# A change to a kernel

A Trainium2 kernel in raw Bass. Each change is traced through the code before it is run; then its result is given, and at the end why.

## The inputs

From the reference program:

~~~python
D_MODEL = 2048
BATCH = 1
SEQ = 256
DEPTH = 2
DEC_BATCH = 8
DEC_SEQ = 4
PAST_LEN = 1024
PAGE_SIZE = 128
D_A = D_MODEL // 2
A_GROUPS = 8
A_CHUNK = 128
B_HEADS = 8
B_HEAD_DIM = (D_MODEL // 2) // B_HEADS
D_B = B_HEADS * B_HEAD_DIM
MOBA_BLOCK = 256
MOBA_TOPK = 3
Q_BLOCK = 128
D_C = D_MODEL
CONV_W = 31
N_AB = (DEPTH + 1) // 2
N_CONV = DEPTH // 2
EPS = 1e-6
NEG = -1e30
kernel_name = 'hybrid_chunkmlp_moba_conformer_decode_step'
_drawn_inputs = setup_inputs
def setup_inputs(seed: int = 0) -> dict:
    key = jax.random.key(seed)
    ks = jax.random.split(key, 32)
    f = jnp.float32
    n_pages = PAST_LEN // PAGE_SIZE
    n_phys = (DEC_BATCH * n_pages * 5) // 4
    nrm = lambda k, s, sc: jax.random.normal(k, s, f) * sc
    d_ab_in = 3 * D_A + 4 * D_B
    perm = jax.random.permutation(ks[5], n_phys)[:DEC_BATCH * n_pages]
    return {
        'x_prompt': nrm(ks[0], (BATCH, SEQ, D_MODEL), 1.0),
        'x_sample': nrm(ks[1], (DEC_BATCH, DEC_SEQ, D_MODEL), 1.0),
        'cache_b_k': nrm(ks[2], (N_AB, n_phys, PAGE_SIZE, B_HEADS, B_HEAD_DIM), 1.0),
        'cache_b_v': nrm(ks[3], (N_AB, n_phys, PAGE_SIZE, B_HEADS, B_HEAD_DIM), 1.0),
        'state_c_conv': nrm(ks[4], (N_CONV, DEC_BATCH, CONV_W - 1, D_C), 0.5),
        'page_table': perm.reshape(DEC_BATCH, n_pages).astype(jnp.int32),
        'c_prompt': nrm(ks[6], (BATCH, D_MODEL), 1.0),
        'c_sample': nrm(ks[7], (DEC_BATCH, D_MODEL), 1.0),
        'ada_w': nrm(ks[8], (DEPTH, D_MODEL, 3 * D_MODEL), 0.5 * D_MODEL ** -0.5),
        'ada_b': nrm(ks[9], (DEPTH, 3 * D_MODEL), 0.01),
        'norm_g': 1.0 + nrm(ks[10], (DEPTH, D_MODEL), 0.05),
        'ab_w_in': nrm(ks[11], (N_AB, D_MODEL, d_ab_in), D_MODEL ** -0.5),
        'a_ln_g': 1.0 + nrm(ks[12], (N_AB, D_A), 0.05),
        'a_ln_b': nrm(ks[13], (N_AB, D_A), 0.05),
        'a_ws': nrm(ks[14], (N_AB, A_GROUPS, A_CHUNK, A_CHUNK), A_CHUNK ** -0.5),
        'a_bs': 1.0 + nrm(ks[15], (N_AB, A_GROUPS, A_CHUNK), 0.1),
        'ab_w_out': nrm(ks[16], (N_AB, D_A + D_B, D_MODEL), (D_A + D_B) ** -0.5),
        'c_w_in': nrm(ks[17], (N_CONV, D_MODEL, 3 * D_C), D_MODEL ** -0.5),
        'c_conv_w': nrm(ks[18], (N_CONV, CONV_W, D_C), CONV_W ** -0.5),
        'c_conv_b': nrm(ks[19], (N_CONV, D_C), 0.01),
        'c_ln_g': 1.0 + nrm(ks[20], (N_CONV, D_C), 0.05),
        'c_ln_b': nrm(ks[21], (N_CONV, D_C), 0.05),
        'c_w_out': nrm(ks[22], (N_CONV, D_C, D_MODEL), D_C ** -0.5),
        'final_norm_g': 1.0 + nrm(ks[23], (D_MODEL,), 0.05),
    }
def setup_inputs(seed=0):
    import zlib
    import numpy as np
    out = dict(_drawn_inputs(seed))
    spreads = {}
    factors = {'ada_b': 3.653, 'a_bs': 5.728, 'c_conv_b': 8.0, 'c_ln_g': 8.0, 'c_ln_b': 8.0}
    for name, (base, spread) in spreads.items():
        noise = np.random.default_rng([zlib.crc32(name.encode()), seed]).standard_normal(out[name].shape)
        drawn = base * np.exp(spread * noise) if base else spread * noise
        out[name] = __import__('jax').numpy.asarray(drawn.astype(out[name].dtype))
    for name, factor in factors.items():
        out[name] = (out[name] * factor).astype(out[name].dtype)
    return out
~~~

## The kernel

This version passes the check below. Parts that the changes do not touch are left out, as marked.

~~~python
from contextlib import ExitStack
import concourse.bass as bass
from concourse import mybir
F32 = mybir.dt.float32
F32R = mybir.dt.float32r
I32 = mybir.dt.int32
ACT = mybir.ActivationFunctionType
ALU = mybir.AluOpType
AX = mybir.AxisListType
P = 128
D = 2048
KC = D // P
SEQ = 256
NS, DS = 8, 4
SR0 = SEQ
R = SEQ + NS * DS
HEADS, HD = 8, 128
# ... lines 18 to 29 left out
SLOPES = [2.0 ** (-8.0 * (h + 1) / HEADS) for h in range(HEADS)]
# ... lines 31 to 38 left out
EXPOS = HALO + DS
def trunk(nc, x_prompt, x_sample, cache_k, cache_v, state_conv, page_table, c_prompt, c_sample, ada_w, ada_b,
# ... lines 41 to 59 left out
    with ExitStack() as ctx:
        def sb(name, shape, dt=F32):
            return ctx.enter_context(nc.sbuf_tensor(name, shape, dt))
        def sem(name):
            return ctx.enter_context(nc.semaphore(name))
# ... lines 65 to 71 stand in the diff
        WLO = sb("WLO", [P, 4, 4, 256], F32R)
        XR = sb("XR", [P, 4, 2048])
        CT = sb("CT", [P, KC, 32])
        ADA = sb("ADA", [P, 48, NC9])
        VT = sb("VT", [P, 208])
        IDENT = sb("IDENT", [P, P])
# ... lines 78 to 81 left out
        PS = ctx.enter_context(nc.psum_tensor("PS", [P, 8, 512], F32))
        ACC = [0, 1, 2, 3]
        M0, M1, M2, M3 = 4, 5, 6, 7
# ... lines 85 to 92 left out
        def A(lo, n, parts=P):
            return ACTS[0:parts, lo:lo + n]
# ... lines 95 to 121 left out
        VROW = [A(6912, DA), A(7936, DA)]
        KROW = [A(9216, DA), A(10240, DA), A(14208, DA, 32)]
        VNEW = A(4608, DA, 32)
        PMASK = A(13824, 384)
        PP = [A(14208, 384), A(14592, 384)]
# ... lines 127 to 133 stand in the diff
        MROW = A(10880, P, 4)
        MFOLD = KSM[0:4, 0:32]
        ALB = A(11008, BLOCK).rearrange("p (h c) -> p h c", h=4)
        SROW = [A(at, 4 * 288).rearrange("p (h c) -> p h c", h=4) for at in (3456, 13824)]
        ZT = A(14976, 2 * R).rearrange("p (c r) -> p c r", r=R)
        ZBS = A(15552, 256).rearrange("p (h r) -> p h r", h=HEADS)
# ... lines 140 to 154 left out
        Z = XR[:].rearrange("p a n -> p (a n)")[:, 0:KC * R].rearrange("p (c r) -> p c r", r=R)
# ... lines 156 to 166 left out
        g_wld, g_w4, g_av, g_avst, g_ln, g_mean, g_vn, g_vca, g_vcd, g_mr = (sem(n) for n in (
# ... lines 168 to 176 left out
        x_rdy = [sem(f"x_rdy{c}") for c in range(4)]
        x_used = [sem(f"x_used{c}") for c in range(4)]
# ... lines 179 to 187 left out
        s_ps, s_pe1, s_pn, s_pt, s_pc, s_po, s_pf = (sem("pa_scores"), sem("pa_exp"), sem("pa_norm"), sem("pa_turned"),
# ... lines 189 to 192 left out
        kt_tr, ks_free, ks_head = sem("k_blocks_turned"), sem("k_scores_read"), sem("k_head_done")
        s_bdz, s_qr, s_bdf = sem("q_spread_zeroed"), sem("q_replicated"), sem("q_spread_filled")
# ... lines 195 to 197 left out
        s_max, s_exp, s_ptt, s_ptc = sem("sm_max"), sem("sm_exp"), sem("probs_turned"), sem("probs_saved")
# ... lines 199 to 223 left out
        def link(eng, who, ins):
            chain_n[who] += 1
            ins.then_inc(chain_sem[who], 1)
            eng.wait_ge(chain_sem[who], chain_n[who])
# ... lines 228 to 231 left out
        def store(eng, dst, src):
            eng.dma_start(dst, src).then_inc(s_out, 16)
# ... lines 234 to 253 left out
        def lo(eng, i):
            c = i % 4
            eng.wait_ge(w_hi, i + 1)
            eng.tensor_tensor(WLO[:, c], WRAW[:, c], WHI[:, c].bitcast(F32), ALU.subtract).then_inc(w_lo[c], 1)
# ... lines 258 to 267 left out
        def rest_part(pe, n, g, read=None):
            i, job, c, kk = 48 + n, 48 + n // 4, n % 4, g // 2
            if g == 0:
                if c == 0:
                    pe.wait_ge(acc_free, job - 1)
                pe.wait_ge(w_lo[i % 4], i // 4 + 1)
            last = product(pe, i, kk, g % 2, 4 * c + kk, bank_pair(job), c == 0 and kk == 0, c == 3 and kk == 3, read)
            if g == 7:
                last.then_inc(w_used, 1)
        def rest_chunk(pe, n):
            for g in range(8):
                rest_part(pe, n, g)
# ... lines 280 to 297 left out
        def split_lo4(eng, p):
            for c in range(4):
                lo(eng, 4 * p + c)
# ... lines 301 to 312 left out
        def need(x, c):
            return 32 * min(x, 16) + 64 * max(0, min(x, 32) - 16) + 32 * max(0, x - 32)
        def load_ada(sp, x, a, c):
            if x:
                sp.wait_ge(x_used[c], x)
            layer, col = (0, 512 * (a // 2 + 4 * (a % 2))) if a < 8 else (0, 512 * a) if a < 12 else (1, 512 * (a - 12))
            for half in range(2):
                k = 4 * c + 2 * half
                sp.dma_start(XR[:, c, half * 1024:(half + 1) * 1024].rearrange("p (k n) -> p k n", k=2),
                             ada_v[layer, :, k:k + 2, col:col + 512]).then_inc(x_rdy[c], 16)
# ... lines 323 to 325 left out
        def ada_sum(pe, x, a, bank, between=None):
            if a:
                pe.wait_ge(ada_done, a)
            for c in range(4):
                pe.wait_ge(x_rdy[c], need(x + 1, c))
                for kk in range(4):
                    last = pe.matmul(PS[32 * kk:32 * kk + 32, bank, :], CT[:, 4 * c + kk, :],
                                     XR[:, c, kk * 512:(kk + 1) * 512], start=c == 0, stop=c == 3)
                last.then_inc(x_used[c], 1)
                if between is not None:
                    between(c)
        def ada_copy(act, x, a, bank):
            act.wait_ge(x_used[3], x + 1)
# ... lines 339 to 341 left out
        def ada_turn(pe, a):
            pe.wait_ge(ada_cp, a + 1)
            for m in range(4):
                last = pe.transpose(PS[:, M1, m * P:(m + 1) * P], ADAS[:, m * P:(m + 1) * P], IDENT[:])
# ... lines 346 to 359 left out
        def add_gated(dve, used, parity, n, seq):
# ... lines 361 to 374 left out
            dve.sem_inc(acc_free, 1)
        def root(act, n):
            act.wait_ge(s_stat, n)
            act.activation(RB, RB, ACT.Sqrt).then_inc(s_root, 1)
# ... lines 379 to 381 left out
        def start_act(act):
# ... lines 383 to 388 left out
            at = 0
            for t, rows in ((norm_g.rearrange("l (k p) -> (l k) p", p=P), 32),
# ... lines 391 to 396 left out
                act.dma_start(VROWS1[at:at + rows, :], t).then_inc(s_vec, 16)
                at += rows
# ... lines 399 to 403 left out
            for t, rows in ((0, P), (1, P), (2, NS * DS)):
# ... lines 405 to 407 left out
                act.activation(XSQ[t], XROW[t], ACT.Square, accum_out=RT[0:rows, t:t + 1]).then_inc(x_sq, 1)
# ... lines 409 to 421 left out
        def x_turn(pe, k):
            if k >= 4:
                pe.wait_ge(xt_cp, k - 3)
            for t, rows in ((0, P), (1, P), (2, NS * DS)):
                last = pe.transpose(PS[:, ACC[k % 4], t * P:t * P + rows], XROW[t][:, k * P:(k + 1) * P],
                                    IDENT[0:rows, 0:rows])
            last.then_inc(xt_tr, 1)
        def start_pe(pe):
            pe.wait_ge(s_ident, 3)
            pe.wait_ge(s_silu, 1)
            for k in range(KC):
                last = pe.transpose(PS[:, M3, k * 32:(k + 1) * 32], CROW[:, k * P:(k + 1) * P], IDENT[0:32, 0:32])
# ... lines 434 to 445 left out
            pe.transpose(PS[:, M2, 0:112], VROWS1, IDENT[0:112, 0:112])
            pe.transpose(PS[:, M2, 112:208], VROWS2, IDENT[0:96, 0:96]).then_inc(s_setup_pe, 1)
# ... lines 448 to 452 left out
            pe.transpose(PS[:, M2, 0:P], ROWSEED, IDENT[:]).then_inc(s_setup_pe, 1)
            pe.wait_ge(x_diag, 1)
            for t, rows in ((0, P), (1, P), (2, NS * DS)):
                last = pe.matmul(PS[:, M3, t * P:t * P + rows], ONES[0:rows, :], DIAG[0:rows, t * P:t * P + rows],
# ... lines 457 to 466 left out
        def start_dve(dve):
            dve.memset(CROW, 0.0).then_inc(s_cz, 1)
            dve.wait_ge(s_setup_pe, 1)
            dve.tensor_copy(CT[:], PS[:, M3, :].rearrange("p (k c) -> p k c", c=32)).then_inc(s_setup_cp, 1)
# ... lines 471 to 480 left out
            for t, rows in ((0, P), (1, P), (2, NS * DS)):
                last = dve.tensor_scalar(DIAG[0:rows, t * P:t * P + rows], IDENT[0:rows, 0:rows], RT[0:rows, t:t + 1], None,
# ... lines 483 to 490 left out
            link(dve, "dve", dve.tensor_copy(RB, PS[:, M3, 0:R]))
# ... lines 492 to 497 left out
            for i in range(1, 4):
                lo(dve, i)
# ... lines 500 to 533 left out
        def start_pool(pool):
            link(pool, "pool", pool.memset(IDENT[:], 0.0))
            pool.affine_select(out=IDENT[:], in_=IDENT[:], compare_op=ALU.not_equal, fill=1.0, base=0,
# ... lines 537 to 550 left out
            pool.sem_inc(s_consts, 1)
# ... lines 552 to 558 left out
            pool.sem_inc(s_consts, 1)
            lo(pool, 0)
# ... lines 561 to 568 left out
        PART_SETS = [ACC[0:2], ACC[2:4], [M2, M3]]
# ... lines 570 to 595 left out
        def qkv_pe(pe):
            for i in range(NQKV):
# ... lines 598 to 602 left out
                if i == 4:
                    pe.wait_ge(s_cw, 16)
                    pe.wait_ge(acc_free, 3)
                    for w in range(CW):
                        last = pe.transpose(PS[:, M3, w * KC:(w + 1) * KC], CWROW[:, w * P:(w + 1) * P], IDENT[0:KC, 0:KC])
# ... lines 608 to 622 left out
        def qkv_dve(dve):
            for i in range(NQKV):
                kg, j = i // PAIRS_QKV, i % PAIRS_QKV
                part_out(dve, i)
                lo(dve, i + 4)
                if i == 3:
                    dve.wait_ge(s_cwt, 1)
                    dve.tensor_copy(CWT[:], PS[:, M3, 0:KC * CW].rearrange("p (w k) -> p k w", k=KC)).then_inc(s_setup_cp, 1)
# ... lines 631 to 643 left out
        FILLS = [(K, 2, 0), (K, 2, 1), (K, 0, 0), (K, 0, 1), (K, 1, 0), (K, 1, 1),
# ... lines 645 to 647 left out
        def row_fill(pe, f):
            t, rt, half = FILLS[f]
            rows = P if rt < 2 else NS * DS
            if f >= 2:
                pe.wait_ge((s_rowc, s_rowc2)[f % 2], f // 2)
            for x in range(4):
                last = pe.transpose(PS[0:rows, (M2, M3)[f % 2], x * P:(x + 1) * P],
                                    t[:, 4 * half + x, rt * P:rt * P + rows], IDENT[:])
            last.then_inc(s_rowt, 1)
        def row_copy(eng, f):
            t, rt, half = FILLS[f]
            rows = P if rt < 2 else NS * DS
            dst = FILL_ROWS[f][:, half * 512:(half + 1) * 512]
            eng.wait_ge(s_rowt, f + 1)
            if f % 2 == 0:
                return eng.activation(dst, PS[0:rows, M2, :], ACT.Copy)
            return eng.tensor_copy(dst, PS[0:rows, M3, :])
        def rows_pool(pool):
# ... lines 666 to 675 left out
            pool.wait_ge(s_po, HEADS)
            pool.memset(BD, 0.0).then_inc(s_bdz, 1)
        def own_scores(pe, b):
            pe.wait_ge(s_qm, 2 - b)
            for h in range(HEADS):
# ... lines 681 to 692 left out
        def mask_q(dve, b):
            for h in range(HEADS):
# ... lines 695 to 705 left out
        def prompt_turn(pe, g):
            pe.wait_ge(s_pn, g + 1)
            if g:
                pe.wait_ge(s_pc, g)
            else:
                pe.wait_ge(s_rowc, 6)
            for t in range(3):
                last = pe.transpose(PS[:, M2, t * P:(t + 1) * P], PP[g % 2][:, t * P:(t + 1) * P], IDENT[:])
            last.then_inc(s_pt, 1)
        def prompt_out(pe, g):
            pe.wait_ge(s_pc, g + 1)
            if g:
                pe.wait_ge(s_pf, g)
# ... lines 719 to 722 left out
            pe.matmul(PS[:, M3, 0:P], v0, pt[:, 0:P], start=True, stop=True)
            pe.matmul(PS[:, M3, P:2 * P], v0, pt[:, P:2 * P], start=True, stop=False)
            pe.matmul(PS[:, M3, P:2 * P], v1, pt[:, 2 * P:384], start=False, stop=True).then_inc(s_po, 1)
        def prompt_pe(pe):
            rest_chunk(pe, 0)
# ... lines 728 to 730 left out
            rest_chunk(pe, 1)
# ... lines 732 to 735 left out
            rest_chunk(pe, 2)
# ... lines 737 to 739 left out
            rest_chunk(pe, 3)
            pe.wait_ge(ada_done, 12)
            own_scores(pe, 1)
            for h in range(HEADS + 1):
                if h < HEADS:
# ... lines 745 to 747 left out
                if h < HEADS:
                    rest_chunk(pe, HEAD_CHUNKS[h][0])
# ... lines 750 to 753 left out
                if h < HEADS and h % 2:
                    rest_chunk(pe, HEAD_CHUNKS[h][1])
# ... lines 756 to 766 left out
        def prompt_copy(act, g):
# ... lines 768 to 770 left out
            act.activation(PPT[g % 2], PS[:, M2, 0:384], ACT.Copy).then_inc(s_pc, 1)
        def prompt_act(act):
# ... lines 773 to 779 left out
            for h in range(HEADS + 1):
                if h:
                    prompt_copy(act, h - 1)
                if h < HEADS:
# ... lines 784 to 806 left out
        def prompt_take(dve, g):
            dve.wait_ge(s_po, g + 1)
            dve.tensor_copy(Q[:, g, 0:SEQ], PS[:, M3, 0:SEQ]).then_inc(s_pf, 1)
        def prompt_dve(dve):
            row_copy(dve, 7).then_inc(s_rowc2, 1)
            lo(dve, 52)
            row_copy(dve, 9).then_inc(s_rowc2, 1)
            lo(dve, 53)
# ... lines 815 to 818 left out
            lo(dve, 54)
# ... lines 820 to 822 left out
            for h in range(HEADS + 1):
                if h < HEADS:
# ... lines 825 to 831 left out
                if h in (1, 3, 5, 7):
                    lo(dve, 51 + HEAD_CHUNKS[h][0])
                    prompt_take(dve, h - 1)
                    lo(dve, 51 + HEAD_CHUNKS[h][1])
                    ada_home(dve, 12 + h // 2)
                elif h < HEADS:
                    lo(dve, 51 + HEAD_CHUNKS[h][0])
# ... lines 839 to 842 left out
        def load_pages(sp, x, u, regs, c, cache):
            sp.wait_ge(x_used[c], x)
            for j2 in range(2):
                for t in range(2):
                    at = 512 * (2 * j2 + t)
                    sp.dma_start(XR[:, c, at:at + 512],
                                 cache[bass.ds(regs[2 * (2 * (c % 2) + j2) + t], 1), :, 512 * (c // 2):512 * (c // 2) + 512]
                                 ).then_inc(x_rdy[c], 16)
        def page_numbers(sp, u):
# ... lines 852 to 885 stand in the diff
                eng.wait_ge(s_bdz, 1)
            for i in tokens:
                src = PS[32 * i:32 * i + 32, M3, :].rearrange("p (x h q) -> p x h q", h=2, q=DS)
                for h2 in range(2):
                    at = 32 * h2 + DS * i
                    dst = BD[32 * i:32 * i + 32, :, at:at + DS]
                    if tokens[0]:
                        eng.activation(dst, src[:, :, h2, :], ACT.Copy).then_inc(s_bdf, 1)
                    else:
# ... lines 895 to 901 stand in the diff
                if u % 4 == 0:
                    pe.wait_ge(s_bdf, 8 + 2 * u)
            for e in range(4):
# ... lines 905 to 911 stand in the diff
            pe.wait_ge(ks_free, 4 * b + 4)
            if b:
                pe.wait_ge(s_ptc, 3)
            pe.matmul(PS[:, M1, 0:16], SAME, GATE.rearrange("p h n -> p (h n)"), start=True, stop=True).then_inc(s_gs, 1)
        def max_turn(pe, b):
            pe.wait_ge(s_rm, b + 1)
            pe.transpose(PS[0:4, M1, 0:P], RMAX, IDENT[:]).then_inc(s_mt, 1)
        def max_back(pe, b):
            pe.wait_ge(s_mf, b + 1)
            pe.transpose(PS[:, M1, 128:132], MROW, IDENT[0:4, 0:4]).then_inc(s_mb, 1)
        def z_sum(pe, b):
            pe.wait_ge(s_exp, 4 * b + 4)
# ... lines 924 to 944 stand in the diff
            if f < 2:
                act.activation(PT[:, b, 4 * f:4 * f + 4, :], src.rearrange("p (t c) -> p t c", c=P),
                               ACT.Copy).then_inc(s_ptc, 1)
            else:
                act.activation(PT[0:32, b, 8, :], src[0:32, 0:P], ACT.Copy).then_inc(s_ptc, 1)
        def k_pe(pe):
# ... lines 951 to 971 stand in the diff
                        pe.wait_ge(s_bdf, 8)
# ... lines 973 to 991 stand in the diff
            if x:
                act.wait_ge(zt_use, x)
            act.activation(ZT, PS[:, bank_pair(job)[0]:bank_pair(job)[0] + 2, 0:R], ACT.Silu).then_inc(zt_rdy, 1)
            act.wait_ge(zt_rdy, x + 1)
            act.sem_inc(acc_free, 1)
        VAS = A(2304, 2 * R).rearrange("p (c r) -> p c r", r=R)
        VAT = SCR[:, R:3 * R].rearrange("p (c r) -> p c r", r=R)
        def va_sums(pool):
# ... lines 1000 to 1006 left out
            for x in range(4):
                pool.wait_ge(g_ln, x + 1)
# ... lines 1009 to 1017 left out
        def row_exp(act, b):
            act.wait_ge(s_max, b + 1)
            for g in range(4):
                act.activation(SROW[b][:, g, :], SROW[b][:, g, :], ACT.Exp, bias=NMAX[:, g:g + 1],
                               accum_out=ZSUM[:, g:g + 1]).then_inc(s_exp, 1)
        def row_norm(act, b):
            act.wait_ge(s_rz, b + 1)
            for g in range(4):
                act.activation(SROW[b][:, g, :], SROW[b][:, g, :], ACT.Identity, scale=RZ[:, g:g + 1]).then_inc(s_nrm, 1)
        def k_act(act):
# ... lines 1028 to 1051 stand in the diff
                dve.tensor_scalar(ALB[:, g, :], IOTA, TOKROW, SLOPE[:, g:g + 1], ALU.add, ALU.mult)
        def same_rows(dve):
            link(dve, "dve", dve.tensor_reduce(SAME1.rearrange("p (x q) -> p x q", q=DS),
                                               IDENT[:].rearrange("p (x i q) -> p x q i", i=4, q=DS), AX.X, ALU.add))
            for i in range(4):
                dve.tensor_copy(SAME.rearrange("p (x i q) -> p i x q", i=4, q=DS)[:, i],
                                SAME1.rearrange("p (x q) -> p x q", q=DS))
        def scores_take(dve, u):
            b, tp = u // 4, u % 4
            dve.wait_ge(ks_head, 8 * u + 8)
            src = PS[:, (M0, M2)[u % 2], 0:BLOCK].rearrange("p (h c) -> p h c", h=4)
            dve.tensor_reduce(GATE[:, :, tp], src, AX.X, ALU.add)
            dve.tensor_tensor(SROW[b][:, :, 64 * tp:64 * tp + 64], src, ALB, ALU.add).then_inc(ks_free, 1)
        def choose_blocks(dve, b):
# ... lines 1066 to 1077 left out
            dve.tensor_copy(SROW[b][:, :, BLOCK:BLOCK + 32], OWN[:, b])
        def rows_add(dve, b, first):
            blk = SROW[b][:, :, 64 * first:64 * first + 128].rearrange("p h (n c) -> p h n c", n=2)
            dve.tensor_tensor(blk, blk, bc(PEN[:, :, first:first + 2].unsqueeze(3), [P, 4, 2, 64]), ALU.add).then_inc(s_pen, 1)
        def rows_max(dve, b):
            dve.wait_ge(s_pen, 2 * b + 2)
            dve.tensor_reduce(RMAX, SROW[b], AX.X, ALU.max).then_inc(s_rm, 1)
        def max_fold(dve, b):
            dve.wait_ge(s_mt, b + 1)
            fold = MFOLD.rearrange("p (x q) -> p x q", q=DS)
            link(dve, "dve", dve.tensor_reduce(fold, PS[0:4, M1, 0:P].rearrange("p (x i q) -> p x q i", i=4, q=DS),
                                               AX.X, ALU.max, negate=True))
            dve.tensor_copy(MROW.rearrange("p (x i q) -> p x i q", i=4, q=DS),
                            bc(fold.unsqueeze(2), [4, 8, 4, DS])).then_inc(s_mf, 1)
        def max_take(dve, b):
            dve.wait_ge(s_mb, b + 1)
            dve.tensor_copy(NMAX, PS[:, M1, 128:132]).then_inc(s_max, 1)
        def z_invert(dve, b):
            dve.wait_ge(s_zs, b + 1)
            dve.reciprocal(RZ, PS[:, M1, 0:4]).then_inc(s_rz, 1)
# ... lines 1098 to 1102 left out
        def va_centre(dve, x):
            va = VA[:, 2 * x:2 * x + 2, :]
            dve.tensor_tensor(va, va, bc(RB.unsqueeze(1), [P, 2, R]), ALU.subtract).then_inc(g_ln, 1)
        def va_scale(dve, half):
            va = VA[:, 4 * half:4 * half + 4, :]
            if half == 0:
                dve.wait_ge(s_root, 2)
            dve.tensor_tensor(va, va, bc(RB.unsqueeze(1), [P, 4, R]), ALU.mult).then_inc(g_vr, 1)
        def k_dve(dve):
            dve.memset(CMP, 0.0)
            own_take(dve, 0)
            dve.wait_ge(s_kv, 16 * 5)
            dve.wait_ge(s_po, HEADS)
# ... lines 1116 to 1159 stand in the diff
                for j in range(4):
                    pe.matmul(PS[32 * j:32 * j + 32, M2 + half, :], PT[0:32, b, 8, 32 * j:32 * j + 32],
                              VNEW[:, half * 512:half * 512 + 512], start=True, stop=False, skip_group_check=True)
        def v_half(pe, v, half):
            b, tp = v // 4, v % 4
            for c in (2 * half, 2 * half + 1):
                pe.wait_ge(x_rdy[c], need(25 + v, c))
            for t in range(2):
                for j in range(4):
                    at = 512 * (2 * (j % 2) + t)
                    last = pe.matmul(PS[32 * j:32 * j + 32, M2 + half, :], PT[:, b, 2 * tp + t, 32 * j:32 * j + 32],
                                     XR[:, 2 * half + j // 2, at:at + 512], start=False, stop=False, skip_group_check=True)
                    if t == 1 and j % 2:
                        last.then_inc(x_used[2 * half + j // 2], 1)
        def o_scale(dve, b):
            dve.wait_ge(x_used[3], 28 + 4 * b)
            dve.tensor_scalar(OROW.rearrange("p (a n) -> p a n", a=2), PS[:, M2:M3 + 1, :], 1.0, None,
                              ALU.mult).then_inc(o_row, 1)
        def o_turn(pe, b):
            pe.wait_ge(o_row, b + 1)
            for h in range(HEADS):
                last = pe.transpose(PS[:, M2 + h // 4, (h % 4) * P:(h % 4 + 1) * P], OROW[:, h * P:(h + 1) * P], IDENT[:])
            last.then_inc(o_tr, 1)
        def o_place(dve, b):
            dve.wait_ge(o_tr, b + 1)
            dve.wait_ge(zt_use, 4)
            for h in range(HEADS):
                src = PS[:, M2 + h // 4, (h % 4) * P:(h % 4 + 1) * P].rearrange("p (j g q) -> p j g q", j=4, g=HEADS)[:, :, h, :]
# ... lines 1188 to 1191 left out
        def va_turn(pe, c):
            for half in range(2):
                for x in range(4):
                    last = pe.transpose(PS[:, M0 + half, x * P:(x + 1) * P], VA[:, 4 * half + x, c * P:(c + 1) * P], IDENT[:])
# ... lines 1196 to 1199 left out
            for g in range(GC):
                last = pe.matmul(PS[:, M0 + g // 4, (g % 4) * P:(g % 4 + 1) * P], VAROW[:, g * P:(g + 1) * P],
                                 WST[:, g, :], start=True, stop=True)
            last.then_inc(g_mix, 1)
# ... lines 1204 to 1210 stand in the diff
                    pe.wait_ge(ks_free, 8)
                    pe.wait_ge(s_stat, 2)
                    v_start(pe, 0)
                if m == 2:
# ... lines 1215 to 1219 left out
                if m == 16:
                    o_turn(pe, 0)
                if m == 17:
                    pe.wait_ge(o_cp, 1)
# ... lines 1224 to 1234 stand in the diff
                    for g in range(GC):
                        last = pe.transpose(PS[:, M0 + g // 4, (g % 4) * P:(g % 4 + 1) * P], WSROW[:, g, :], IDENT[:])
                    last.then_inc(g_wst, 1)
                if m == 11:
# ... lines 1239 to 1248 left out
                if m == 18:
                    pe.wait_ge(g_mr, 4)
                    for g in range(GC):
                        last = pe.transpose(PS[0:NS * DS, M0 + g // 4, (g % 4) * P:(g % 4 + 1) * P], VA[:, g, SR0:R], IDENT[:])
# ... lines 1253 to 1263 left out
        def v_act(act):
            for m in range(32):
# ... lines 1266 to 1272 left out
                if m == 8:
                    probs_save(act, 1, 0)
                    probs_save(act, 1, 1)
                if m == 9:
                    probs_save(act, 1, 2)
# ... lines 1278 to 1300 left out
        def mix_add(dve, c, half):
            va = VA[:, 4 * half:4 * half + 4, c * P:(c + 1) * P]
            dve.wait_ge(g_mix, c + 1)
            dve.wait_ge(g_bs, 16)
            dve.tensor_tensor(va, PS[:, M0 + half, :].rearrange("p (g t) -> p g t", t=P), BSB[:, 4 * half:4 * half + 4, :],
# ... lines 1306 to 1328 left out
        def v_dve(dve):
            for m in range(32):
                if m == 0:
                    scores_take(dve, 7)
                lo(dve, 83 + m)
                if m == 1:
                    choose_blocks(dve, 1)
                    rows_add(dve, 1, 0)
                    rows_add(dve, 1, 2)
                    rows_max(dve, 1)
                if m == 2:
                    gate_b(dve, 3)
                if m == 3:
                    max_fold(dve, 1)
                if m == 4:
                    max_take(dve, 1)
                if m == 6:
                    z_invert(dve, 1)
# ... lines 1347 to 1382 left out
        def gmlp_pool(pool):
            pool.wait_ge(ks_head, 64)
# ... lines 1385 to 1391 left out
            pool.wait_ge(s_ptt, 6)
# ... lines 1393 to 1445 left out
        def out0_dve(dve):
# ... lines 1447 to 1450 left out
            for q in range(16):
                if q < 15:
                    lo(dve, 115 + 2 * q)
# ... lines 1454 to 1457 left out
                if q < 14:
                    lo(dve, 116 + 2 * q)
# ... lines 1460 to 1496 left out
        def state_turn(pe, f):
# ... lines 1498 to 1507 left out
            for x in range(4):
                last = pe.transpose(PS[:, STB[f], x * 120:(x + 1) * 120], STROW[t][:, 4 * g + x, :], IDENT[0:120, 0:120])
# ... lines 1510 to 1517 left out
        def norm1_pe(pe):
            pe.wait_ge(n1_add, 6)
            pe.wait_ge(o_cp, 2)
            for x in range(2):
                pe.matmul(PS[:, M3, 0:R], ONES[:], S2[:, x, :], start=x == 0, stop=False)
            pe.wait_ge(n1_sq, 7)
            for x in range(2):
                pe.matmul(PS[:, M3, 0:R], ONES[:], SQ2[6 % 3][:, x, :], start=False, stop=False)
            state_turn(pe, 0)
            pe.wait_ge(n1_last, 1)
            for x in range(2):
                last = pe.matmul(PS[:, M3, 0:R], ONES[:], SQ2[7 % 3][:, x, :], start=False, stop=x == 1)
# ... lines 1530 to 1536 left out
        def norm1_act(act):
# ... lines 1538 to 1546 left out
            act.activation(RB, PS[:, M3, 0:R], ACT.Sqrt, bias=RT[:, 3:4], scale=1.0 / D).then_inc(s_root, 1)
# ... lines 1548 to 1594 left out
        PSA, PSB = PS[:, M2, 0:R], PS[:, M3, 0:R]
# ... lines 1596 to 1607 left out
        def spread(act, m, piece):
            lo, hi = (0, 17) if piece == 0 else (17, EXPOS)
# ... lines 1610 to 1615 left out
            gp = g[:, lo:]
            src = bass.AP(tensor=gp.tensor, offset=gp.offset, ap=[gp.ap[0], [1, hi - lo], [4, 64]])
            act.activation(EX[:, lo:hi, 0:64], src, ACT.Copy)
            srcs = g[:, SEQ + HALO:GP].rearrange("p (s o) -> p o s", o=EXPOS)[:, lo:hi, :]
            act.activation(EX[:, lo:hi, 64:TAPROWS], srcs, ACT.Copy).then_inc(s_ex, 1)
# ... lines 1621 to 1687 left out
        XF = XR[:].rearrange("p a n -> p (a n)")
# ... lines 1689 to 1699 left out
        def tail_turn(pe, f):
            if f >= 2:
                pe.wait_ge(cp_cp, f - 1)
            for x in range(4):
                last = pe.transpose(PS[0:62, (M2, M3)[f % 2], x * P:(x + 1) * P], CL[:, 4 * f + x, :], IDENT[:])
# ... lines 1705 to 1727 left out
        def z_act(act):
            for z in range(8):
# ... lines 1730 to 1756 left out
                if z == 4:
                    root(act, 4)
# ... lines 1759 to 1766 left out
        def tail_copy(act, f):
            act.wait_ge(cp_tr, f + 1)
            act.activation(CPROW[:, 512 * f:512 * f + 512], PS[0:62, (M2, M3)[f % 2], :], ACT.Copy).then_inc(cp_cp, 1)
        def z_dve(dve):
# ... lines 1771 to 1787 left out
            for q in range(4):
                y = Y[:, 4 * q:4 * q + 4, :]
                dve.tensor_tensor(y, y, bc(RB.unsqueeze(1), [P, 4, R]), ALU.mult).then_inc(ln_r, 1)
                lo(dve, 4 * (P_Z + 6) + q)
            for k in range(KC):
                if k % 4 == 0:
                    lo(dve, 4 * (P_Z + 7) + k // 4)
                if k == 14:
                    for x in range(12):
                        if x % 4 == 0:
                            lo(dve, 4 * P_OUT1 + x // 4)
# ... lines 1799 to 1804 left out
            lo(dve, 4 * P_OUT1 + 3)
# ... lines 1806 to 1816 left out
        RBANK = [ACC[0], M2, M3]
        def final_turn(pe, f):
            g, rt = f // 3, f % 3
            rows = P if rt < 2 else NS * DS
# ... lines 1821 to 1823 left out
            for x in range(4):
                last = pe.transpose(PS[0:rows, FB[f], x * P:(x + 1) * P], YF[:, 4 * g + x, rt * P:rt * P + rows], IDENT[:])
# ... lines 1826 to 1842 left out
        def row_sums(pe, sq, start, stop):
            for rt in range(3):
                rows = P if rt < 2 else NS * DS
                for x in range(2):
                    last = pe.matmul(PS[0:rows, RBANK[rt], 0:1], sq[:, x, rt * P:rt * P + rows], ONES[:, 0:1],
                                     start=start and x == 0, stop=stop and x == 1)
            return last
        def last_square(act, x):
            act.wait_ge(s_res, 16 + x + 1)
            if x < 6:
                if x:
                    act.wait_ge(n2_add, x)
                act.activation(PS[:, M2:M3 + 1, 0:R], XT[:, 2 * x:2 * x + 2, :], ACT.Square).then_inc(n2_sq, 1)
# ... lines 1856 to 1859 left out
        def last_add(dve, x):
            dve.wait_ge(n2_sq, x + 1)
            if x == 0:
                dve.tensor_copy(SF, PS[:, M2:M3 + 1, 0:R]).then_inc(n2_add, 1)
            else:
                dve.wait_ge(n2_add, x)
                dve.tensor_tensor(SF, PS[:, M2:M3 + 1, 0:R], SF, ALU.add).then_inc(n2_add, 1)
        def row_view(f):
            g, rt = f // 3, f % 3
            rows = P if rt < 2 else NS * DS
            return YROW[rt][:, 512 * g:512 * g + 512], PS[0:rows, FB[f], :], rows, rt
        def out1_act(act):
# ... lines 1872 to 1888 left out
            dst, src, rows, rt = row_view(10)
            act.activation(dst, src, ACT.Identity, scale=RT[0:rows, rt:rt + 1]).then_inc(f_end1, 1)
        def row_copy_out(act, f):
            act.wait_ge(f_tr, f + 1)
            dst, src, rows, rt = row_view(f)
            act.activation(dst, src, ACT.Copy).then_inc(f_cpa, 1)
        def row_copy_dve(dve, f):
            dve.wait_ge(f_tr, f + 1)
            dst, src, rows, rt = row_view(f)
            dve.tensor_copy(dst, src).then_inc(f_cpd, 1)
        def out1_dve(dve):
# ... lines 1900 to 1911 left out
            for rt in range(3):
                rows = P if rt < 2 else NS * DS
                last = dve.tensor_scalar(RT[0:rows, rt:rt + 1], PS[0:rows, RBANK[rt], 0:1], 1.0 / D, EPS, ALU.mult, ALU.add)
# ... lines 1915 to 1923 left out
            dst, src, rows, rt = row_view(9)
            dve.tensor_scalar(dst, src, RT[:, 0:1], None, ALU.mult).then_inc(f_end0, 1)
            dve.tensor_scalar(YROW[2][:, 0:1536], YROW[2][:, 0:1536], RT[0:NS * DS, 2:3], None, ALU.mult)
            dst, src, rows, rt = row_view(11)
            dve.tensor_scalar(dst, src, RT[0:rows, 2:3], None, ALU.mult).then_inc(f_end0, 1)
# ... lines 1929 to 1936 left out
        def _(sp):
# ... lines 1938 to 1948 left out
                w_load(sp, i)
            sp.wait_ge(s_ptab, 16)
            regs = page_numbers(sp, 0)
            for c in range(4):
# ... lines 1953 to 1975 stand in the diff
                while i < upto:
                    w_load(sp, i)
                    i += 1
                load_ada4(sp, 16 + a, a)
# ... lines 1980 to 2059 left out
            pool.wait_ge(s_ks, 16)
            pool.wait_ge(g_avst, 16)
            pool.wait_ge(s_out, 16 * OUTS[0])
def kernel(**inputs):
# ... lines 2064 to 2070 stand in the diff
    outs = [(1, SEQ, D), (NS, DS, D), (1, 1, SEQ, HEADS, HD), (1, 1, SEQ, HEADS, HD), (1, NS, DS, HEADS, HD),
            (1, NS, DS, HEADS, HD), (1, NS, DS, DA), (1, 1, HALO, D), (1, NS, HALO, D)]
    arrays, args = {}, []
    for name in names:
        a = np.ascontiguousarray(inputs[name])
# ... lines 2076 to 2082 left out
~~~

## The check

Each version is built for the chip and then run in the instruction-level simulator with its race detector on. The run must end, and the outputs must be finite and agree with the reference within bounds. A version can fail by a data race, a semaphore race, a deadlock, NaN or inf, wrong values, a read of memory that it has not written, or a refusal by the build. The simulator fills memory that was never written with NaN and refuses most reads of bytes that still belong to an earlier tile.

## Change 1, to the kernel above

~~~diff
--- before.py
+++ after.py
@@ -65,7 +65,7 @@
         XT = sb("XT", [P, KC, R])
         HH = sb("HH", [P, KC, R], F32R)
         HL = sb("HL", [P, KC, R], F32R)
-        NACT = 56 * R
+        NACT = 56 * R + 2048
         ACTS = sb("ACTS", [P, NACT])
         WRAW = sb("WRAW", [P, 4, 4, 256])
         WHI = sb("WHI", [P, 4, 4, 256], F32R)
@@ -127,7 +127,7 @@
         PPT = [A(14976, 384), A(15360, 384)]
         BD = A(5632, 3072).rearrange("p (x w) -> p x w", w=48)
         OQ = A(5632, 768).rearrange("p (j g w) -> p j g w", j=4, g=4)
-        KT = A(8704, 2048).rearrange("p (b x n) -> p b x n", b=2, x=8)
+        KT = [A(at, 1024).rearrange("p (x n) -> p x n", x=8) for at in (8704, 9728, 56 * R, 56 * R + 1024)]
         SAME = A(10752, P)
         IOTA = A(10880, 64)
         SAME1 = A(10944, 32)
@@ -852,34 +852,30 @@
             b, tp = u // 4, u % 4
             return [sp.value_load(PTAB[0:1, (4 * b + j) * NPAGE + 2 * tp + t:(4 * b + j) * NPAGE + 2 * tp + t + 1],
                                   min_val=0, max_val=kc_v.shape[0] - 1) for j in range(4) for t in range(2)]
-        def k_turn(dve, u, h):
-            half, x = h // 4, h % 4
-            if 8 * u + h >= 2:
-                dve.wait_ge(ks_head, 8 * u + h - 1)
-            for c in (2 * half, 2 * half + 1):
-                if x == 0:
-                    dve.wait_ge(x_rdy[c], need(17 + u, c))
-                last = dve.transpose(KT[:, h % 2, 4 * (c % 2):4 * (c % 2) + 4, :],
-                                     XR[:, c].rearrange("p (a n) -> p a n", a=4)[:, :, P * x:P * x + P])
-                last.then_inc(kt_tr, 1)
-                if x == 3:
-                    dve.wait_ge(kt_tr, 16 * u + 2 * h + c % 2 + 1)
-                    dve.sem_inc(x_used[c], 1)
-        def q_spread(pe, b):
-            if b:
-                pe.wait_ge(g_ln, 1)
-            else:
-                pe.wait_ge(s_pc, HEADS)
-                pe.wait_ge(s_pf, HEADS)
+        def k_turn(dve, u, c):
+            half = c // 2
+            dve.wait_ge(x_rdy[c], need(17 + u, c))
+            for x in range(4):
+                if c % 2 == 0 and (u or half):
+                    dve.wait_ge(ks_head, 8 * u + 4 * half + x - 3)
+                dve.transpose(KT[x][:, 4 * (c % 2):4 * (c % 2) + 4, :],
+                              XR[:, c].rearrange("p (a n) -> p a n", a=4)[:, :, P * x:P * x + P]).then_inc(kt_tr, 1)
+            dve.wait_ge(kt_tr, 16 * u + 4 * c + 4)
+            dve.sem_inc(x_used[c], 1)
+        def q_spread(pe, b, e):
+            if e == 0:
+                if b:
+                    pe.wait_ge(g_ln, 1)
+                else:
+                    pe.wait_ge(s_pc, HEADS)
+                    pe.wait_ge(s_pf, HEADS)
             rhs = Q[:, :, SR0 + 16 * b:SR0 + 16 * b + 16].rearrange("p h (s i) -> p s h i", i=DS)
-            for e in range(4):
-                for i in range(4):
-                    for s in range(4):
-                        last = pe.matmul(PS[32 * i:32 * i + 32, M3, P * e + 32 * s:P * e + 32 * s + 32],
-                                         IDENT[:, 32 * e:32 * e + 32], rhs[:, s], start=True, stop=True)
+            for i in range(4):
+                dst = PS[32 * i:32 * i + 32, M3, P * e:P * e + P].rearrange("p (s h i) -> p s h i", s=4, h=HEADS)
+                last = pe.matmul(dst, IDENT[:, 32 * e:32 * e + 32], rhs, start=True, stop=True)
             last.then_inc(s_qr, 1)
         def q_fill(eng, b, tokens):
-            eng.wait_ge(s_qr, b + 1)
+            eng.wait_ge(s_qr, 4 * b + 4)
             if b:
                 eng.wait_ge(ks_head, 32)
             else:
@@ -895,7 +891,7 @@
                         eng.tensor_copy(dst, src[:, :, h2, :]).then_inc(s_bdf, 1)
         def k_scores(pe, u, h):
             g, h2, bank = h // 2, h % 2, (M0, M2)[u % 2]
-            pe.wait_ge(kt_tr, 16 * u + 2 * h + 2)
+            pe.wait_ge(kt_tr, 16 * u + 8 * (h // 4) + 4 + h % 4 + 1)
             if h == 0:
                 if u > 1:
                     pe.wait_ge(ks_free, u - 1)
@@ -905,7 +901,7 @@
                 for j in range(4):
                     x = (4 * e + j) * 4 + g
                     last = pe.matmul(PS[32 * j:32 * j + 32, bank, 64 * g:64 * g + 64], BD[:, x, 16 * h2:16 * h2 + 32],
-                                     KT[:, h % 2, 2 * j:2 * j + 2, 32 * e:32 * e + 32],
+                                     KT[h % 4][:, 2 * j:2 * j + 2, 32 * e:32 * e + 32],
                                      start=h2 == 0 and e == 0, stop=h2 == 1 and e == 3)
             last.then_inc(ks_head, 1)
         def gate_sum(pe, b):
@@ -924,21 +920,22 @@
             pe.matmul(PS[:, M1, 0:4], SAME, ZSUM, start=True, stop=True).then_inc(s_zs, 1)
         def probs_bank(b, f):
             return M1 if f != 1 else (M3, M0)[b]
-        def probs_turn(pe, b, f):
-            if f == 0:
+        def probs_turn(pe, b, t):
+            f = t // 4
+            if t == 0:
                 pe.wait_ge(s_nrm, 4 * b + 4)
-            if f == 1 and b == 0:
+            if t == 4 and b == 0:
                 pe.wait_ge(s_stat, 2)
-            if f == 2:
+            if t == 8:
                 pe.wait_ge(s_ptc, 3 * b + 1)
             rows = IDENT[:].rearrange("p (x i q) -> p i x q", i=4, q=DS)
-            for t in range(4 * f, min(9, 4 * f + 4)):
-                for g in range(4):
-                    for i in range(4 if t < 8 else 1):
-                        dst = PS[32 * i:32 * i + 32, probs_bank(b, f), (t % 4) * P:(t % 4 + 1) * P]
-                        last = pe.matmul(dst.rearrange("p (j r) -> p j r", j=4)[:, :, 8 * g:8 * g + 8],
-                                         SROW[b][:, g, 32 * t:32 * t + 32], rows[:, i], start=True, stop=True)
-            last.then_inc(s_ptt, 1)
+            for g in range(4):
+                for i in range(4 if t < 8 else 1):
+                    dst = PS[32 * i:32 * i + 32, probs_bank(b, f), (t % 4) * P:(t % 4 + 1) * P]
+                    last = pe.matmul(dst.rearrange("p (j r) -> p j r", j=4)[:, :, 8 * g:8 * g + 8],
+                                     SROW[b][:, g, 32 * t:32 * t + 32], rows[:, i], start=True, stop=True)
+            if t in (3, 7, 8):
+                last.then_inc(s_ptt, 1)
         def probs_save(act, b, f):
             act.wait_ge(s_ptt, 3 * b + f + 1)
             src = PS[:, probs_bank(b, f), :]
@@ -951,21 +948,20 @@
             pe.wait_ge(ada_done, 16)
             pe.wait_ge(s_pb, HEADS)
             own_scores(pe, 0)
-            q_spread(pe, 0)
             for u in range(8):
                 for s in range(16):
-                    if (u, s) == (3, 11):
-                        q_spread(pe, 1)
                     rest_part(pe, 16 + 2 * u + s // 8, s % 8)
-                    if u == 0 and s >= 8:
-                        k_scores(pe, 0, s - 8)
-                    if u and s % 2:
-                        k_scores(pe, u, s // 2)
-                    if (u, s) == (4, 7):
+                    if u == 0 and s < 4:
+                        q_spread(pe, 0, s)
+                    if s % 2 and u + s // 8:
+                        k_scores(pe, u if s > 8 else u - 1, s // 2 % 4 if s > 8 else 4 + s // 2)
+                    if u == 3 and 10 < s < 15:
+                        q_spread(pe, 1, s - 11)
+                    if (u, s) == (4, 13):
                         gate_sum(pe, 0)
-                    if (u, s) == (5, 3):
+                    if (u, s) == (5, 13):
                         max_turn(pe, 0)
-                    if (u, s) == (5, 7):
+                    if (u, s) == (6, 3):
                         max_back(pe, 0)
                     if (u, s) == (2, 15):
                         pe.wait_ge(va_sum, 3)
@@ -973,19 +969,18 @@
                         for x in range(2):
                             last = pe.matmul(PS[:, M3, 0:R], ONES[:], VAS[:, x, :], start=x == 0, stop=x == 1)
                         last.then_inc(g_mean, 1)
-                    if (u, s) == (6, 1):
+                    if (u, s) == (6, 13):
                         z_sum(pe, 0)
-                    if (u, s) == (6, 9):
-                        probs_turn(pe, 0, 0)
-                        probs_turn(pe, 0, 1)
-                    if (u, s) == (6, 13):
-                        probs_turn(pe, 0, 2)
+                    if u == 7 and 6 < s < 16:
+                        probs_turn(pe, 0, s - 7)
                     if (u, s) == (5, 1):
                         pe.wait_ge(s_sq, 7)
                         pe.wait_ge(s_bdf, 16)
                         for x in range(2):
                             last = pe.matmul(PS[:, M3, 0:R], ONES[:], VAS[:, x, :], start=x == 0, stop=x == 1)
                         last.then_inc(s_sqmm, 1)
+            for h in range(4, HEADS):
+                k_scores(pe, 7, h)
         def silu_zt(act, job, x):
             act.wait_ge(w_used, 48 + 4 * (job - 47))
             act.wait_ge(acc_free, job)
@@ -1028,24 +1023,26 @@
             act.wait_ge(s_kv, 16 * 5)
             act.wait_ge(s_po, HEADS)
             for u in range(8):
-                if u in (0, 4):
-                    q_fill(act, u // 4, (2, 3))
+                if u == 0:
+                    q_fill(act, 0, (2, 3))
                 hi(act, 67 + 2 * u)
                 if u < 2:
                     for x in (2 * u, 2 * u + 1):
                         act.wait_ge(acc_free, 49 + x)
                         act.activation(VA[:, 2 * x:2 * x + 2, :], VA[:, 2 * x:2 * x + 2, :], ACT.Gelu_apprx_tanh).then_inc(g_act, 1)
+                if u == 4:
+                    q_fill(act, 1, (2, 3))
                 if u in (2, 4, 6):
                     silu_zt(act, 51 + u // 2, u // 2 - 1)
                 if u == 6:
+                    root(act, 2)
+                if u == 7:
                     row_norm(act, 0)
                 hi(act, 68 + 2 * u)
-                if u == 5:
+                if u == 6:
                     row_exp(act, 0)
-                    root(act, 2)
-                if u == 6:
-                    for f in range(3):
-                        probs_save(act, 0, f)
+            for f in range(3):
+                probs_save(act, 0, f)
         def key_bias(dve):
             dve.wait_ge(s_iota, 1)
             for g in range(4):
@@ -1116,44 +1113,43 @@
             key_bias(dve)
             same_rows(dve)
             for u in range(8):
-                if u == 4:
-                    q_fill(dve, 1, (0, 1))
-                for h in range(HEADS):
-                    if (u, h) == (0, 2):
+                for c in range(4):
+                    if (u, c) == (0, 2):
                         q_fill(dve, 0, (0, 1))
-                    k_turn(dve, u, h)
-                    if u and h == 1:
+                    if (u, c) == (4, 2):
+                        q_fill(dve, 1, (0, 1))
+                    if (u, c) == (5, 3):
+                        rows_max(dve, 0)
+                    if (u, c) == (6, 0):
+                        max_fold(dve, 0)
+                    if (u, c) == (6, 1):
+                        max_take(dve, 0)
+                    if (u, c) == (7, 0):
+                        z_invert(dve, 0)
+                    if u and c == 2:
                         scores_take(dve, u - 1)
-                    if h == 2:
-                        lo(dve, 67 + 2 * u)
-                    if h == 6:
-                        lo(dve, 68 + 2 * u)
-                    if u == 4 and h == 4:
+                    k_turn(dve, u, c)
+                    if c % 2 == 0:
+                        lo(dve, 67 + 2 * u + c // 2)
+                    if (u, c) == (5, 0):
                         choose_blocks(dve, 0)
-                    if u == 4 and h in (5, 6):
-                        rows_add(dve, 0, 2 * (h - 5))
-                    if u == 4 and h == 7:
-                        rows_max(dve, 0)
-                    if (u, h) == (5, 2):
-                        max_fold(dve, 0)
-                    if (u, h) == (5, 4):
-                        max_take(dve, 0)
-                    if (u, h) == (6, 2):
-                        z_invert(dve, 0)
-                    if u in (2, 4, 6) and h == 3:
+                    if u == 5 and c in (1, 2):
+                        rows_add(dve, 0, 2 * c - 2)
+                    if u in (2, 4, 6) and c == 3:
                         gate_b(dve, u // 2 - 1)
-                    if (u, h) == (3, 0):
+                    if (u, c) == (3, 0):
                         dve.wait_ge(g_mean, 1)
                         link(dve, "dve", dve.tensor_scalar(RB, PS[:, M3, 0:R], 1.0 / DA, None, ALU.mult))
-                    if u == 3 and h in (2, 3, 4, 6):
-                        va_centre(dve, min(h - 2, 3))
-                    if (u, h) == (5, 5):
+                        va_centre(dve, 0)
+                    if u == 3 and c:
+                        va_centre(dve, c)
+                    if (u, c) == (5, 3):
                         dve.wait_ge(s_sqmm, 1)
                         dve.wait_ge(g_ln, 4)
                         link(dve, "dve", dve.tensor_scalar(RB, PS[:, M3, 0:R], 1.0 / DA, EPS, ALU.mult, ALU.add))
                         dve.reciprocal(RB, RB).then_inc(s_stat, 1)
-                    if u == 6 and h in (4, 6):
-                        va_scale(dve, h // 2 - 2)
+                    if (u, c) in ((6, 2), (7, 2)):
+                        va_scale(dve, u - 6)
         def v_start(pe, b):
             pe.wait_ge(s_ptc, 3 * b + 3)
             for half in range(2):
@@ -1204,7 +1200,10 @@
         def v_pe(pe):
             for m in range(32):
                 v, half = m // 4, m % 4 // 2
-                rest_chunk(pe, 32 + m)
+                for g in range(8):
+                    rest_part(pe, 32 + m, g)
+                    if m == 7:
+                        probs_turn(pe, 1, g)
                 if m == 0:
                     gate_sum(pe, 1)
                 if m == 1:
@@ -1224,11 +1223,8 @@
                     v_start(pe, 1)
                 if m % 2:
                     v_half(pe, v, half)
-                if m == 7:
-                    probs_turn(pe, 1, 0)
-                    probs_turn(pe, 1, 1)
                 if m == 8:
-                    probs_turn(pe, 1, 2)
+                    probs_turn(pe, 1, 8)
                 if m == 9:
                     pe.wait_ge(g_ws, 1)
                     pe.wait_ge(s_ptc, 6)
@@ -1953,23 +1949,24 @@
                 load_pages(sp, 16, 0, regs, c, kc_v)
             for i in range(69, 72):
                 w_load(sp, i)
+            regs = page_numbers(sp, 1)
             for s in range(32):
                 u, c = s // 4 + 1, s % 4
-                if c == 0:
-                    regs = page_numbers(sp, u % 8)
                 load_pages(sp, 16 + u, u, regs, c, kc_v if u < 8 else vc_v)
+                if c == 3:
+                    regs = page_numbers(sp, (u + 1) % 8)
                 if s % 2:
                     w_load(sp, 72 + s // 2)
             for k in range(16):
                 v, half = k // 2 + 1, k % 2
                 w_load(sp, 88 + 2 * k)
-                if half == 0 and v < 8:
-                    regs = page_numbers(sp, v)
                 for c in (2 * half, 2 * half + 1):
                     if v < 8:
                         load_pages(sp, 24 + v, v, regs, c, vc_v)
                     else:
                         load_ada(sp, 32, 16, c)
+                if half and v < 7:
+                    regs = page_numbers(sp, v + 1)
                 w_load(sp, 89 + 2 * k)
             i = 120
             for a, upto in ((17, 123), (18, 129), (19, 135), (20, 141)):
@@ -2064,7 +2061,7 @@
     import numpy as np
     import concourse.bacc as bacc
     from concourse.bass_utils import run_bass_kernel_spmd
-    nc = bacc.Bacc("TRN2", target_bir_lowering=False, num_devices=1)
+    nc = bacc.Bacc("TRN2", target_bir_lowering=False, num_devices=1, dynamic_dma_scratch_size=8192)
     names = ["x_prompt", "x_sample", "cache_b_k", "cache_b_v", "state_c_conv", "page_table", "c_prompt", "c_sample",
              "ada_w", "ada_b", "norm_g", "ab_w_in", "a_ln_g", "a_ln_b", "a_ws", "a_bs", "ab_w_out",
              "c_w_in", "c_conv_w", "c_conv_b", "c_ln_g", "c_ln_b", "c_w_out", "final_norm_g"]
~~~

### Trace

1. Hunks in order.
 - `NACT` grows by 2048 floats.
 - `KT` becomes four [P,8,128] buffers, at 8704, 9728, 16128 and 17152.
 - `k_turn` goes per page group c, touching `kt_tr`, `ks_head`, `x_used`.
 - `q_spread` goes per e with 128-column matmuls into M3, so `s_qr` counts to 4 per b.
 - `k_scores` gets a new `kt_tr` target and `KT[h % 4]`.
 - `probs_turn` goes per t (banks M1, M3, M0; `s_ptt`).
 - The `k_pe`, `k_act` and `k_dve` schedules move.
 - `v_pe` spreads `probs_turn(pe, 1, g)` over m=7.
 - SP reads page registers earlier.
 - `dynamic_dma_scratch_size=8192` is passed.

2. Space. The growth is 2048*4 = 8192 bytes per partition. The Trainium skill's SBUF page puts the descriptor scratch at 16 KiB per partition; 8192 gives back 8 KiB, so the balance is zero. 56*R = 16128, and the last buffer ends at 18176 = NACT, in bounds. The printed views end at or below 16128 (`ZBS` ends at 15808). Whether a Pool DMA needs more than 8 KiB of ring stands in left-out lines; this stays a small open risk.

3. `kt_tr` numbers. Transposes run c then x, so (u,c,x) brings the count to 16u+4c+x+1. Head h needs c = 2*(h//4)+1 and x = h%4, giving 16u+8*(h//4)+4+h%4+1, which is the new wait. For u=0, h=0 that is 5; for u=7, h=7 it is 128. Both halves are then written, so no unwritten `KT` byte is read.

4. Overwriting `KT[x]`. The previous reader is the head four earlier, index 8u+4half+x-4, complete at `ks_head` 8u+4half+x-3, the value waited. Odd c follows that wait on the same engine. At u=0, half=0 there is no earlier head. Old owners of 8704 onward (the `KROW` and `VROW[1]` stores, and PE's reads of `VROW[1]`) are covered by `s_kv` and `s_po` in `k_dve`; the two upper buffers are new memory. `x_used[c]` rises after `kt_tr` 16u+4c+4, all four reads of XR[:, c].

5. `q_spread` shapes. `dst` is [32,4,8,4] and `rhs` [128,4,8,4], with three free dims in `rhs` (steps 4, R, 1). That fits a 4-D operand, and 128 columns fit one bank. Column P*e+32s+4h+i matches the old layout. `start=True` clears bits but not data, so earlier e keep their values. `q_fill` waits 4b+4 = 4, then 8: all e landed. DVE reads quadrants 0 and 1 of M3, ACT quadrants 2 and 3, so there is no collision.

6. Does M3 get overwritten early? At (2,15) PE waits `s_bdf` 8 before the mean. At (3,11) e=0 waits `g_ln` 1, posted by `va_centre(dve, 0)` after the linked RB copy out of M3. At (5,1) PE waits `s_bdf` 16. Probs t=4 waits `s_stat` 2, after DVE read M3 in (5,3). All ordered.

7. `k_scores` placement. At u=0, s=9,11,13,15 give heads 0..3 of u=0; at u=1, s=1..7 give (0,4..7), then (1,0..3); after the loop come (7,4..7). Every head runs once, in order, and pairs 2g, 2g+1 stay adjacent in their bank. Bank reuse: (4,9) waits `ks_free` 3, which is `scores_take(2)` at DVE (3,2), the last reader of M0.

8. Deadlock at the start. PE now issues `rest_part` for n=16 before `q_spread(0)`. It needs `acc_free` 51 and `w_lo` of 64. The printed `k_act` and `k_dve` contain no release of those jobs ahead of `q_fill`, and the gelu waits up to 52, so they must be released in the prompt phase, whose lines are left out in part. DVE `q_fill(0)` sits before `k_turn(0,2)`, whose first `ks_head` wait is for 1; PE's head 0 needs only `k_turn(0,1)` and `s_bdf` 8. No cycle.

9. Middle trip, u=4. `k_turn(4,0)` waits 29..32, met at PE (4,1)..(4,7), which need only u=3 transposes, lo 72, done at DVE (2,2), and `acc_free` 53, posted by `silu_zt` at ACT u=2. DVE `q_fill(1)` and ACT `q_fill(1)` wait `ks_head` 32; PE (4,9) waits `s_bdf` 16. `scores_take(3)` follows, so `gate_sum` at (4,13) gets `ks_free` 4. ACT's hi(75) precedes `q_fill`, so lo(75) is not blocked. BD is rewritten only after its last b=0 reader.

10. Softmax chain. `choose_blocks` at (5,0) consumes `gate_sum`; `scores_take(4)` overwrites GATE only at (5,2). `rows_add` at (5,1) and (5,2) uses 0 and 2; `rows_max` at (5,3) meets `s_pen` 2. `max_turn` at PE (5,13), `max_fold` at DVE (6,0) before `k_turn`, `max_back` at PE (6,3), `max_take` at (6,1) before `k_turn(6,1)`, which (6,9) needs: forward each time. ACT hi(80) needs chunk 76, done at PE (6,7); then `row_exp`, and `z_sum` at (6,13). `z_invert` at (7,0) precedes `k_turn(7,0)`.

11. Last trip. `row_norm` at ACT u=7 follows hi(81), which needs PE stage 6 only; PE (7,7) waits `s_nrm` 4 after chunk 78's final part, so hi(82) can pass. `s_ptt` rises at t=3 (s=10), t=7 (s=14) and t=8. t=8 at s=15 waits `s_ptc` 1, given by `probs_save(act, 0, 0)` after hi(82). Does `ks_head` 64, which Pool waits on, still cover the SROW[0] reads? The added last four heads come after t=8 in PE order, and matmuls complete in order, so yes.

12. VA chain. `va_centre` runs 0..3 at (3,0..3). RB is rewritten at (5,3) after `g_ln` 4; `root` at ACT u=6 waits `s_stat` 2; `va_scale` waits `s_root` 2 at (6,2). `gate_b` at c=3 lies behind silu in ACT u=2,4,6, and `zt_use` is met one stage pair earlier.

13. v phase. PE m=7 waits `s_nrm` 8 at g=0, before chunk 87 ends. If `row_norm(act, 1)` stood after hi(91) this would block, but the `m == 8` block is printed without it and its place is in left-out lines before that block. `z_invert(1)` at DVE m=6 supports a place at m≤7, needing only PE m=6. M0 was last read by `scores_take(6)`, covered by `ks_free` 8 at m=1. `probs_turn(pe, 1, 8)` at m=8 waits `s_ptc` 4, as ACT m=8 supplies.

14. SP. `page_numbers(sp, 1)` feeds u=1; s=27 loads set 0 for u=8 (V pages of v=0); s=31 loads set 1 for v=1; k odd loads v+1 up to 7. Each set is read after the last use of the one before, so eight values live at a time.

15. No fault follows from the printed lines. The riskiest new access is the write of `KT[x]` four heads ahead, closed by `dve.wait_ge(ks_head, 8 * u + 4 * half + x - 3)`. Left over are the hidden place of `row_norm(1)` (deadlock) and the halved scratch (build). The forecast is a pass.

Verdict before the run: it passes the check (chance of passing: 83 in 100).

### Result

The version deadlocked.

~~~text
DeadlockException: Deadlock detected!
simulate(): machine quiescent with 44 timeline(s) still parked — deadlock:
  core 0 I-13890: parked on SemWait { wait: SyncWait { sync_type: semaphore, id: 144, ant_name: Some("w_used"), wait_mode: sem_ge_imm, wait_value: Some(76), wait_reg: None }, receive_overhead_ns: 8 }
  core 0 I-1452: parked on SemWait { wait: SyncWait { sync_type: semaphore, id: 141, ant_name: Some("w_lo2"), wait_mode: sem_ge_imm, wait_value: Some(20), wait_reg: None }, receive_overhead_ns: 0 }
  core 0 I-15943: parked on SemWait { wait: SyncWait { sync_type: semaphore, id: 188, ant_name: Some("k_head_done"), wait_mode: sem_ge_imm, wait_value: Some(44), wait_reg: None }, receive_overhead_ns: 7 }
  core 0 I-18037: parked on SemWait { wait: SyncWait { sync_type: semaphore, id: 188, ant_name: Some("k_head_done"), wait_mode: sem_ge_imm, wait_value: Some(64), wait_reg: None }, receive_overhead_ns: 8 }
  core 0 I-6911: parked on SemWait { wait: SyncWait { sync_type: semaphore, id: 193, ant_name: Some("row_maxima"), wait_mode: sem_ge_imm, wait_value: Some(1), wait_reg: None }, receive_overhead_ns: 29 }
[cut]
~~~

## Trying a fix

The list is cut. `row_maxima` at 1 is `max_turn(pe, 0)`, which the change put at PE (5,13). `k_head_done` at 44 is DVE in `k_turn(dve, 5, 2)`, x=3: 8*5+4+3-3. Count 44 comes from head (5,3), which PE issues only at (5,15). `rows_max(dve, 0)` sits at (5,3), behind that `k_turn`, so each waits for the other. The rest follow: `lo` of chunk 78 (`w_lo2` 20) stands behind the same `k_turn`; `w_used` 76 needs chunk 75's last part at (5,15); Pool's 64 is the final head count. The turn must come after head (5,3) and before `max_back` at (6,3). Slot (6,1) suits, leaving DVE a stage of slack. The other printed waits show no such inversion.

~~~diff
--- before.py
+++ after.py
@@ -960,5 +960,5 @@
                     if (u, s) == (4, 13):
                         gate_sum(pe, 0)
-                    if (u, s) == (5, 13):
+                    if (u, s) == (6, 1):
                         max_turn(pe, 0)
                     if (u, s) == (6, 3):
~~~

Head (5,3) now issues before the turn, so DVE finishes `k_turn(5,2)`, chunk 78's `lo` and `rows_max`. At (6,1) PE needs only `k_turn(5,3)`; `max_fold` then precedes `k_turn(6,0)` and feeds `max_back` at (6,3). `max_take` still precedes `k_turn(6,1)`, needed at (6,9). M1's gate sums were read before `s_rm` rose. Risks are a hidden later fault: the unseen place of `row_norm(act, 1)` against PE m=7, or the smaller scratch. Chance of passing: 85 in 100.

The patched version passed the check.

The run confirms the cure: the deadlock is gone, and the hidden `row_norm(act, 1)` and halved scratch were harmless here (not run on a chip). The patch moves one turn four slots later and drops no wait. "The turn must come after head (5,3)" is false: both `rows_add(dve, 0, 2)` and `rows_max` could go before `k_turn(5,2)`. "A stage of slack" is two slots. Besides head (5,4)'s wait for `k_turn(5,3)`, (6,1) holds the turn's own wait on `s_rm`, whose post `rows_max` stands before `k_turn(5,3)` on DVE; chunk 76's waits stand at (6,0). That the gate sums were read rests on left-out lines.

## Why change 1 failed

The rule comes from the code: each stream waits in program order, so a post stands behind every earlier wait of its engine. Before the change, `rows_max` followed `k_turn(4,7)`, which waited `ks_head` 38, given by head (4,5) at PE (4,11), well ahead of `max_turn` at (5,3). The Trainium skill's overview gives each engine its own stream, synchronized only through semaphores, so a chip would hang too (not run).

The trace in hindsight. Step 10 went wrong: "`rows_max` at (5,3) meets `s_pen` 2. `max_turn` at PE (5,13) ... forward each time." It checked `rows_max` against its own wait and took (5,3) before (5,13) as forward, without asking what DVE has to pass to reach (5,3). It treated the PE and DVE stage labels as if they marched together.

Step 4 held the formula and step 7 the slots of heads 0..3. Putting u = 5, half = 1, x = 3 into the first and looking up the head in the second shows it two slots after `max_turn`. Step 9 did such a check for u = 4, but only for `k_turn(4,0)`.

Step 15's "No fault follows from the printed lines" is therefore false, and the wait it named as the safeguard of the riskiest access is the one that closes the cycle. The halved scratch of step 2 was no fault here; the patched version keeps it.

To carry over. When a change moves waits or posts in the engines' streams, take each cross-engine wait that it affects, list every earlier wait on the posting engine, and follow each to the instructions that post its count. None of those posts may stand behind the waiting instruction, either directly on its own engine or through a wait on another engine.
